# Down projection: operand loads separated from operand preparation, with deeper prefetch and a gradual preparation ramp

A Trainium2 kernel in Tile, reviewed for correctness before it was run.

## The reference

~~~python
import math
import jax, jax.numpy as jnp
from jax import lax
import numpy as np
D_MODEL = 1024
BATCH = 1
SEQ = 1024
DEPTH = 1
DEC_BATCH = 1
DEC_SEQ = 512
PAST_LEN = 128
MIX_WIDTH = D_MODEL
MLA_HEADS = 8
QK_NOPE = 64
QK_ROPE = 32
V_HEAD = 64
MLA_WIDTH = MLA_HEADS * V_HEAD
Q_LORA = 256
KV_LORA = 256
FNET_GROUPS = 4
FNET_WIDTH = MIX_WIDTH - MLA_WIDTH
FNET_GROUP_DIM = FNET_WIDTH // FNET_GROUPS
IN_COLS = Q_LORA + KV_LORA + QK_ROPE + FNET_WIDTH
D_FF = 2816
CONV_W = 3
ROPE_THETA = 10000.0
RMS_EPS = 1e-6
Q_BLOCK = 128
ATTN_SCALE = 1.0 / math.sqrt(QK_NOPE + QK_ROPE)
kernel_name = "hybrid_mla_fnet_convffn_encoder"
def rmsnorm(x, g):
    xf = x.astype(jnp.float32)
    out = xf * lax.rsqrt(jnp.mean(xf * xf, axis=-1, keepdims=True) + RMS_EPS)
    return (out * g.astype(jnp.float32)).astype(x.dtype)
def rope_tables(seq_len):
    pos = jnp.arange(seq_len, dtype=jnp.float32)
    inv_freq = ROPE_THETA ** (-jnp.arange(0, QK_ROPE, 2, dtype=jnp.float32) / QK_ROPE)
    ang = pos[:, None] * inv_freq[None, :]
    return jnp.cos(ang), jnp.sin(ang)
def apply_rope(x, cos, sin):
    xf = x.astype(jnp.float32)
    x1, x2 = jnp.split(xf, 2, axis=-1)
    out = jnp.concatenate([x1 * cos - x2 * sin, x2 * cos + x1 * sin], axis=-1)
    return out.astype(x.dtype)
def mla(c_q, c_kv, k_rope_raw, g_q, w_uq, g_kv, w_ukv):
    b, s, _ = c_q.shape
    cos, sin = rope_tables(s)
    q = (rmsnorm(c_q, g_q) @ w_uq).reshape(b, s, MLA_HEADS, QK_NOPE + QK_ROPE)
    q_nope = q[..., :QK_NOPE]
    q_rope = apply_rope(q[..., QK_NOPE:], cos[None, :, None, :], sin[None, :, None, :])
    kv = (rmsnorm(c_kv, g_kv) @ w_ukv).reshape(b, s, MLA_HEADS, QK_NOPE + V_HEAD)
    k_nope = kv[..., :QK_NOPE]
    v = kv[..., QK_NOPE:]
    k_rope = apply_rope(k_rope_raw, cos[None], sin[None])
    nb = s // Q_BLOCK
    qn_blk = q_nope.reshape(b, nb, Q_BLOCK, MLA_HEADS, QK_NOPE).transpose(1, 0, 2, 3, 4)
    qr_blk = q_rope.reshape(b, nb, Q_BLOCK, MLA_HEADS, QK_ROPE).transpose(1, 0, 2, 3, 4)
    def block(args):
        qn, qr = args
        scores = (jnp.einsum('bqhd,bkhd->bhqk', qn, k_nope, preferred_element_type=jnp.float32)
                  + jnp.einsum('bqhr,bkr->bhqk', qr, k_rope, preferred_element_type=jnp.float32)) * ATTN_SCALE
        probs = jax.nn.softmax(scores, axis=-1).astype(v.dtype)
        return jnp.einsum('bhqk,bkhd->bqhd', probs, v)
    out = lax.map(block, (qn_blk, qr_blk))
    return out.transpose(1, 0, 2, 3, 4).reshape(b, s, MLA_WIDTH)
def fourier_mix(u, w_fnet):
    b, s, _ = u.shape
    ug = u.reshape(b, s, FNET_GROUPS, FNET_GROUP_DIM).astype(jnp.float32)
    fr = jnp.fft.fftn(ug, axes=(1, 3), norm="ortho").real.astype(u.dtype)
    out = jnp.einsum('bsgc,gcd->bsgd', fr, w_fnet)
    return out.reshape(b, s, FNET_WIDTH)
def dwconv_centred(h, w, bias):
    s = h.shape[1]
    half = CONV_W // 2
    hp = jnp.pad(h, ((0, 0), (half, half), (0, 0)))
    out = bias
    for j in range(CONV_W):
        out = out + hp[:, j:j + s, :] * w[j]
    return out
def conv_ffn(h, w_gate, w_up, conv_w, conv_b, w_down):
    gate = dwconv_centred(h @ w_gate, conv_w, conv_b)
    act = jax.nn.gelu(gate, approximate=True) * (h @ w_up)
    return act @ w_down
def trunk(x, g_pre_mix, w_in, g_q, w_uq, g_kv, w_ukv, w_fnet, w_out, g_post_mix,
          g_pre_ffn, w_gate, w_up, conv_w, conv_b, w_down, g_post_ffn):
    for l in range(DEPTH):
        h = rmsnorm(x, g_pre_mix[l])
        p = h @ w_in[l]
        c_q = p[..., :Q_LORA]
        c_kv = p[..., Q_LORA:Q_LORA + KV_LORA]
        k_rope = p[..., Q_LORA + KV_LORA:Q_LORA + KV_LORA + QK_ROPE]
        f_in = p[..., Q_LORA + KV_LORA + QK_ROPE:]
        a = mla(c_q, c_kv, k_rope, g_q[l], w_uq[l], g_kv[l], w_ukv[l])
        f = fourier_mix(f_in, w_fnet[l])
        mix = jnp.concatenate([a, f], axis=-1) @ w_out[l]
        x = x + rmsnorm(mix, g_post_mix[l])
        h = rmsnorm(x, g_pre_ffn[l])
        x = x + rmsnorm(conv_ffn(h, w_gate[l], w_up[l], conv_w[l], conv_b[l], w_down[l]), g_post_ffn[l])
    return x
def setup_inputs(seed: int = 0) -> dict:
    key = jax.random.key(seed)
    ks = jax.random.split(key, 20)
    f32 = jnp.float32
    def nrm(k, shape, fan_in):
        return jax.random.normal(k, shape, f32) * (fan_in ** -0.5)
    def gain(k, dim):
        return 1.0 + 0.02 * jax.random.normal(k, (DEPTH, dim), f32)
    return {
        "x_prompt": jax.random.normal(ks[0], (BATCH, SEQ, D_MODEL), f32),
        "x_sample": jax.random.normal(ks[1], (DEC_BATCH, DEC_SEQ, D_MODEL), f32),
        "g_pre_mix": gain(ks[2], D_MODEL),
        "w_in": nrm(ks[3], (DEPTH, D_MODEL, IN_COLS), D_MODEL),
        "g_q": gain(ks[4], Q_LORA),
        "w_uq": nrm(ks[5], (DEPTH, Q_LORA, MLA_HEADS * (QK_NOPE + QK_ROPE)), Q_LORA),
        "g_kv": gain(ks[6], KV_LORA),
        "w_ukv": nrm(ks[7], (DEPTH, KV_LORA, MLA_HEADS * (QK_NOPE + V_HEAD)), KV_LORA),
        "w_fnet": nrm(ks[8], (DEPTH, FNET_GROUPS, FNET_GROUP_DIM, FNET_GROUP_DIM), FNET_GROUP_DIM),
        "w_out": nrm(ks[9], (DEPTH, MIX_WIDTH, D_MODEL), MIX_WIDTH),
        "g_post_mix": gain(ks[10], D_MODEL),
        "g_pre_ffn": gain(ks[11], D_MODEL),
        "w_gate": nrm(ks[12], (DEPTH, D_MODEL, D_FF), D_MODEL),
        "w_up": nrm(ks[13], (DEPTH, D_MODEL, D_FF), D_MODEL),
        "conv_w": nrm(ks[14], (DEPTH, CONV_W, D_FF), CONV_W),
        "conv_b": 0.01 * jax.random.normal(ks[15], (DEPTH, D_FF), f32),
        "w_down": nrm(ks[16], (DEPTH, D_FF, D_MODEL), D_FF),
        "g_post_ffn": gain(ks[17], D_MODEL),
    }
def reference(x_prompt, x_sample, g_pre_mix, w_in, g_q, w_uq, g_kv, w_ukv, w_fnet, w_out,
              g_post_mix, g_pre_ffn, w_gate, w_up, conv_w, conv_b, w_down, g_post_ffn):
    y_prompt = trunk(x_prompt, g_pre_mix, w_in, g_q, w_uq, g_kv, w_ukv, w_fnet, w_out, g_post_mix,
                     g_pre_ffn, w_gate, w_up, conv_w, conv_b, w_down, g_post_ffn)
    y_sample = trunk(x_sample, g_pre_mix, w_in, g_q, w_uq, g_kv, w_ukv, w_fnet, w_out, g_post_mix,
                     g_pre_ffn, w_gate, w_up, conv_w, conv_b, w_down, g_post_ffn)
    return (y_prompt, y_sample)
_drawn_inputs = setup_inputs
def setup_inputs(seed=0):
    import zlib
    import numpy as np
    out = dict(_drawn_inputs(seed))
    spreads = {}
    factors = {'g_pre_mix': 3.33,
     'g_q': 8.0,
     'g_kv': 8.0,
     'g_post_mix': 3.536,
     'g_pre_ffn': 3.388,
     'conv_b': 22.834,
     'g_post_ffn': 17.762}
    for name, (base, spread) in spreads.items():
        noise = np.random.default_rng([zlib.crc32(name.encode()), seed]).standard_normal(out[name].shape)
        drawn = base * np.exp(spread * noise) if base else spread * noise
        out[name] = __import__('jax').numpy.asarray(drawn.astype(out[name].dtype))
    for name, factor in factors.items():
        out[name] = (out[name] * factor).astype(out[name].dtype)
    return out
~~~

## The kernel before

This version passed the check below.

Parts that the change does not touch are left out, as marked.

~~~python
import math
from contextlib import ExitStack
import concourse.bass as bass
import concourse.tile as tile
from concourse import mybir
from concourse.masks import make_identity
from concourse._compat import with_exitstack
F32 = mybir.dt.float32
F32R = mybir.dt.float32r
AF = mybir.ActivationFunctionType
ALU = mybir.AluOpType
AX = mybir.AxisListType
PSUM = bass.MemoryType.PSUM
DRAM = bass.MemoryType.DRAM
P = 128
D = 1024
KT = D // P
S_LONG = 1024
S_SHORT = 512
HEADS = 8
NOPE = 64
ROPE = 32
LORA = 256
GROUPS = 4
D_FF = 2816
NJ = D_FF // P
EPS = 1e-6
ORDER = (7, 0, 1, 2, 3, 4, 5, 6)
ATTN_SCALE = 1.0 / math.sqrt(NOPE + ROPE)
NPG = 51
# ... lines 31 to 42 left out
):
# ... lines 44 to 46 left out
    sb = ctx.enter_context(tc.tile_pool(name="sb", bufs=1))
    psp = ctx.enter_context(tc.tile_pool(name="psp", bufs=1, space=PSUM))
    dr = ctx.enter_context(tc.tile_pool(name="dr", bufs=1, space=DRAM))
    uid = [0]
    def nm(base):
        uid[0] += 1
        return f"{base}_{uid[0]}"
    def pg(shape, dt, base):
        return sb.tile(shape, dt, tag="pg", bufs=NPG, name=nm(base))
    def small(base, n=1, bufs=8):
        return sb.tile([P, n], F32, tag=f"sm_{base}", bufs=bufs, name=nm(base))
    def ps1(base):
        return psp.tile([P, 512], F32, tag="ps", bufs=4, name=nm(base))
    def ps2(base):
        return psp.tile([P, 1024], F32, tag="ps2", bufs=2, name=nm(base))
    def f32(ap):
        return ap.bitcast(F32)
    mm = nc.tensor.matmul
    def load(dst, src):
        nc.sync.dma_start(dst, src)
    def store(dst, src):
# ... lines 68 to 79 left out
    ident = sb.tile([P, P], F32, name="ident")
    make_identity(nc, ident)
    sel = sb.tile([P, P], F32, name="sel")
    mhalf = sb.tile([P, 2], F32, name="mhalf")
    nc.vector.memset(mhalf, -0.5)
    mone = sb.tile([P, 1], F32, name="mone")
    nc.vector.memset(mone, -1.0)
    par = sb.tile([P, P], F32, name="par")
    first_row = {}
    def load_params(col, entries):
# ... lines 90 to 97 left out
        return col, row, rows
    def finish_params(col, row, rows):
        pt0 = ps1("pt0")
        nc.tensor.transpose(pt0[:, 0:row], rows[0:row, :], ident[0:row, 0:row])
        nc.vector.tensor_copy(par[:, col:col + row], pt0[:, 0:row])
    def param(key, i):
        c = first_row[key] + i
        return par[:, c:c + 1]
    def rstd(ss, n, cols=1):
        v = small("v", cols)
        nc.vector.tensor_scalar(out=v, in0=ss, scalar1=1.0 / n, scalar2=EPS, op0=ALU.mult, op1=ALU.add)
        r = small("r", cols)
        nc.gpsimd.tensor_tensor(out=r, in0=v, in1=mhalf[:, 0:cols], op=ALU.pow)
        return r
    def transposed_split(blocks, col, gcol, base):
        pt = ps1(base)
        for b in range(4):
# ... lines 115 to 119 left out
    def seq(x, y, S, tdft, name):
# ... lines 121 to 124 left out
        q.mixT = dr.tile([D, S], F32, name=f"mixT_{name}")
        q.x1 = dr.tile([S, D], F32, name=f"x1_{name}")
# ... lines 127 to 176 left out
    def in_products(w, hT, bs, outs, ks=range(KT)):
        for k in ks:
            wh, wl = w.t[k]
            for b, o in zip(bs, outs):
                s = slice(b * P, (b + 1) * P)
                for part, ww in ((0, wh), (0, wl), (1, wh)):
                    for i in range(2):
                        mm(o[i], hT[k][:, part, s], ww[:, i * 512:(i + 1) * 512],
                           start=(k == 0 and part == 0 and ww is wh), stop=(k == KT - 1 and part == 1))
    def pair_out(wide):
        if wide:
            t = ps2("pc")
# ... lines 189 to 255 left out
    def fourier_table(q, n, eng=None):
# ... lines 257 to 264 left out
        q.tab[n] = (th, tl)
    def fourier_operand(q, key):
        eh = pg([P, 2, 512], F32R, "eh")
        el = pg([P, 2, 512], F32R, "el")
# ... lines 269 to 275 left out
    def fourier_positions(q, g):
        H, Q = q.S // 2, q.S // 4
# ... lines 278 to 280 left out
        py = [ps1("py"), ps1("py")]
        def products(i, cols, terms, first, last):
            o = py[i][:, cols]
            for z, (key, j, n, m, tc) in enumerate(terms):
# ... lines 285 to 309 left out
    def fourier_channels(q, g, w, y):
        S, H, Q = q.S, q.S // 2, q.S // 4
# ... lines 312 to 337 left out
    def fourier_steps(q, w):
# ... lines 339 to 348 left out
        return steps
    def load_attention(ws, w, cols):
        for kt in range(2):
            raw = pg([P, HEADS, cols], F32, "wqkvr")
# ... lines 353 to 400 left out
    def attention_keys(q):
        S, C = q.S, q.C
# ... lines 403 to 427 left out
    def project_q(q, w, h):
        S = q.S
# ... lines 430 to 447 left out
    def scores(q, h, c, b, pr):
        S = q.S
# ... lines 450 to 476 left out
    def attention_finish(q, h, c, pa):
# ... lines 478 to 480 left out
        nc.vector.tensor_tensor(out=t[rows, :], in0=pa[rows, :], in1=t[rows, :], op=ALU.add)
        store(q.mixT[h * 64:(h + 1) * 64, c * 512:(c + 1) * 512], t[rows, :])
    def attention(seqs, w, late, hooks):
        units = [(q, h, c) for q in seqs for h in ORDER for c in range(q.C)]
        LAG = 4
        queue = []
        prev = None
        def weigh():
            q, h, c, kb, t, pa = queue.pop(0)
            values(q, h, kb, t, pa)
            if kb == q.KB - 1:
                attention_finish(q, h, c, pa)
        for i in range(len(units) + 1):
            cur = units[i] if i < len(units) else None
            if cur is None:
                while queue:
                    weigh()
                rest = late()
            prs = []
            pa = None
            after = units[i + 1] if i + 1 < len(units) else None
            for b in range(4):
                if cur is not None:
                    q, h, c = cur
                    for f in hooks.get((q.name, ORDER.index(h), c, b), ()):
                        f()
                    if q.C == 1:
# ... lines 508 to 513 left out
                    prs.append(pr)
                    if after is not None and after[2] == 0:
                        if b == 0:
                            project_q(after[0], w, after[1])
                        if b == 3 and after[1] % 2 == 1 and after[1] != ORDER[0]:
                            project_k(after[0], w, (after[1] + 1) // 2)
                        if b == 3 and after[1] == ORDER[0]:
                            attention_keys(after[0])
                            project_k(after[0], w, 0)
                if prev is not None:
                    q, h, c, ps = prev
                    per = q.KB // 4
                    for kb in range(b * per, (b + 1) * per):
                        t = transpose_p(q, ps, kb)
                        if pa is None:
                            pa = ps1("pa")
                        queue.append((q, h, c, kb, t, pa))
                        if len(queue) > LAG:
                            weigh()
                if cur is None and b == 0:
                    rest()
            prev = (*cur, prs) if cur is not None else None
        while queue:
            weigh()
    def load_wout(k):
        raw = pg([P, D], F32, "wor")
        load(raw, w_out[k * P:(k + 1) * P, :])
        return raw
    def prep_wout(raw, eng=None):
# ... lines 543 to 546 left out
    def broadcast_gain(g):
        t = pg([P, D], F32, "gb")
        load(t, g.to_broadcast([P, D]))
        return t
    def mix_load(q, c):
        raws = []
        for k in range(0, KT, 2):
            raw = pg([P, 2, 512], F32, "mtr")
            load(raw, q.mixT[k * P:(k + 2) * P, c * 512:(c + 1) * 512].rearrange("(k p) s -> p k s", p=P))
            raws.append(raw)
        return raws
    def mix_operands(raws):
        mt = []
        for k, raw in enumerate(raws):
            hi = pg([P, 2, 512], F32R, "mth")
            lo = pg([P, 2, 512], F32R, "mtl")
            split(hi, lo, raw, nc.vector if k % 2 else nc.gpsimd)
            mt += [(hi[:, 0], lo[:, 0]), (hi[:, 1], lo[:, 1])]
        return mt
    HALVES = (slice(0, 512), slice(512, 1024))
    def out_product(b, mt, w):
        s = slice(b * P, (b + 1) * P)
        pm = ps2("pm")
        for k in range(KT):
            ah, al = mt[k]
            wh, wl = w[k]
            for st, mv in ((ah, wh), (ah, wl), (al, wh)):
                for hs in HALVES:
                    mm(pm[:, hs], st[:, s], mv[:, hs], start=(k == 0 and st is ah and mv is wh), stop=(k == KT - 1 and st is al))
        return pm
    def out_finish(q, c, b, pm, gb):
        t0 = c * 512 + b * P
        xb = pg([P, D], F32, "xb")
        load(xb, q.x[t0:t0 + P, :])
        m = pg([P, D], F32, "m")
        ss = small("ss")
# ... lines 583 to 594 left out
    def transpose_h2(q, c, hb):
        for k in range(KT):
            q.h2[k][c] = transposed_split(hb, k * P, param("ffn", k), "h2T")
    def tt(eng, o, a, b, op):
        eng.tensor_tensor(out=o, in0=a, in1=b, op=op)
    def combine_left(a11, a12, a21, a22, base, eng):
        s12, s34 = pg([P, 2, 512], F32, base), pg([P, 2, 512], F32, base)
        n = a11.shape[1]
        s = [t[:, i, 0:n] for t in (s12, s34) for i in range(2)]
        tt(eng, s[0], a21, a22, ALU.add)
        tt(eng, s[1], s[0], a11, ALU.subtract)
        tt(eng, s[2], a11, a21, ALU.subtract)
        tt(eng, s[3], a12, s[1], ALU.subtract)
        return s12, s34
    def combine_right(b11, b12, b21, b22, base, eng, eng2=None):
        t12, t34 = pg([P, 2, 512], F32, base), pg([P, 2, 512], F32, base)
        tt(eng, t12[:, 0, :], b12, b11, ALU.subtract)
        tt(eng, t12[:, 1, :], b22, t12[:, 0, :], ALU.subtract)
        tt(eng2 or eng, t34[:, 0, :], b22, b12, ALU.subtract)
        tt(eng2 or eng, t34[:, 1, :], b21, t12[:, 1, :], ALU.subtract)
        return t12, t34
    def operand(src, base, eng):
        t = pg([P, 2, 512], F32R, base)
        split(t[:, 0, :], t[:, 1, :], src, eng)
        return t
    NPAIR = NJ // 2
    A11, A12, A22, S1, S2, S3, S4 = range(7)
    left = [dr.tile([7, P, 768], F32, name=f"left_{p}") for p in range(NPAIR)]
    def load_weight(w, j):
        raw = pg([P, KT, P], F32, "wr")
        load(raw, w[:, j * P:(j + 1) * P].rearrange("(k p) c -> p k c", p=P))
        return raw
    def convolve(g, t, j, S):
# ... lines 628 to 631 left out
    class ShortGateUp:
        AHEAD = 3
        def __init__(self, q):
            self.q = q
            self.order = [(kind, j) for j in range(NJ) for kind in "gu"]
            self.done = 0
            self.ready = {}
            self.pair = None
        def prepare(self, upto):
            while self.done < min(upto, len(self.order)):
                kind, j = key = self.order[self.done]
                raw = load_weight(w_gate if kind == "g" else w_up, j)
                hi = pg([P, KT, P], F32R, "wh")
                lo = pg([P, KT, P], F32R, "wl")
                split(hi, lo, raw, nc.vector if kind == "u" else nc.gpsimd)
                self.ready[key] = (hi, lo)
                self.done += 1
        def product(self, kind, j, o):
            self.prepare(self.order.index((kind, j)) + 1 + self.AHEAD)
            hi, lo = self.ready.pop((kind, j))
            for k in range(KT):
                for st, part in ((hi, 0), (hi, 1), (lo, 0)):
                    mm(o, st[:, k, :], self.q.h2[k][0][:, part, :], start=(k == 0 and st is hi and part == 0), stop=(k == KT - 1 and st is lo))
            return o
        def unit(self, j):
            S = self.q.S
# ... lines 658 to 663 left out
            pup = self.product("u", j, ps1("up"))
            tt(nc.vector, t, pup, t, ALU.mult)
            if j % 2:
                p, H, ta = j // 2, S // 2, self.pair
                s = combine_left(ta[:, 0, 0:H], ta[:, 1, 0:H], ta[:, 0, H:S], ta[:, 1, H:S], "sa", nc.vector)
                o = left[p].rearrange("i p c -> p i c")[:, :, 512:768]
                store_later(o[:, A11:A12 + 1, :], ta[:, :, 0:H])
                store_later(o[:, A22, :], ta[:, 1, H:S])
                store_later(o[:, S1:S2 + 1, :], s[0][:, :, 0:H])
                store_later(o[:, S3:S4 + 1, :], s[1][:, :, 0:H])
    class LongGateUp:
        def __init__(self, q):
# ... lines 676 to 678 left out
            self.t = None
        def left(self, kk, hb):
            a = []
            for c in range(2):
                t = pg([P, 2, 512], F32, "ha")
                for i in range(2):
                    k = kk + 4 * i
                    pt = ps1("h2T")
                    for b in range(4):
                        nc.tensor.transpose(pt[:, b * P:(b + 1) * P], hb[c][b][:, k * P:(k + 1) * P], ident)
                    if i:
                        nc.vector.tensor_scalar(out=t[:, i, :], in0=pt, scalar1=param("ffn", k), scalar2=None, op0=ALU.mult)
                    else:
                        nc.scalar.activation(t[:, i, :], pt, AF.Copy, scale=param("ffn", k))
                a.append(t)
            s12, s34 = combine_left(a[0][:, 0, :], a[0][:, 1, :], a[1][:, 0, :], a[1][:, 1, :], "hs", nc.vector)
            self.parts = ((A11, a[0][:, 0, :]), (A12, a[0][:, 1, :]), (A22, a[1][:, 1, :]),
                          (S1, s12[:, 0, :]), (S2, s12[:, 1, :]), (S3, s34[:, 0, :]), (S4, s34[:, 1, :]))
        def left_operands(self, kk, n):
            for i, src in self.parts[n]:
                self.a[i][kk] = operand(src, "hl", nc.vector if i % 2 else nc.gpsimd)
        def fetch(self, j):
            if j < NJ and j not in self.raw:
                self.raw[j] = load_weight(w_gate, j), load_weight(w_up, j)
        def weight_steps(self, j):
            if j >= NJ or j in self.w:
                return [lambda: None] * 7
            self.fetch(j)
            g, u = self.raw.pop(j)
            b11, b21, b12, b22 = [t.rearrange("p k c -> p (k c)")[:, h * 512:(h + 1) * 512] for t in (g, u) for h in range(2)]
            w = self.w[j] = {}
            box = {}
            def step(n):
                if n == "b11":
                    box["t"] = combine_right(b11, b12, b21, b22, "wt", nc.gpsimd)
                t12, t34 = box["t"]
                src = dict(b11=b11, t2=t12[:, 1, :], b21=b21, t1=t12[:, 0, :], t3=t34[:, 0, :], t4=t34[:, 1, :], b22=b22)[n]
                w[n] = operand(src, "wx", nc.vector if n in ("t1", "b22") else nc.gpsimd)
            return [lambda n=n: step(n) for n in ("b11", "t2", "b21", "t1", "t3", "t4", "b22")]
        def product(self, o, i, w, start, stop):
            for kk in range(4):
                a, s = self.a[i][kk], slice(kk * P, (kk + 1) * P)
                for wp, ap in ((0, 0), (0, 1), (1, 0)):
                    mm(o, w[:, wp, s], a[:, ap, :], start=(start and kk == 0 and wp == 0 and ap == 0), stop=(stop and kk == 3 and wp == 1), skip_group_check=True)
        def unit(self, j, before_last=None):
            S = self.q.S
            flush()
            if before_last is not None:
                before_last(2)
            nxt = self.weight_steps(j + 1)
            w = self.w.pop(j)
            x, y = ps1("mx"), ps1("my")
            um = pg([P, 2, 512], F32, "um")
            m1, u1 = um[:, 0, :], um[:, 1, :]
            g = pg([P, S], F32, "g")
            uu = pg([P, S], F32, "uu")
            self.product(x, A11, w["b11"], True, True)
            nc.scalar.copy(m1, x)
            nxt[0]()
            self.product(y, S2, w["t2"], True, True)
            tt(nc.vector, u1, y, m1, ALU.add)
            nxt[1]()
            self.product(x, A12, w["b21"], False, True)
            nc.scalar.copy(g[:, 0:512], x)
            nxt[2]()
            z = ps1("mz")
            self.product(z, S1, w["t1"], True, True)
            nxt[3]()
            self.product(y, S3, w["t3"], False, True)
            u2 = m1
            tt(nc.vector, u2, y, m1, ALU.add)
            tt(nc.vector, uu[:, 512:S], z, u2, ALU.add)
            nxt[4]()
            v = ps1("mv")
            self.product(v, A22, w["t4"], True, True)
            tt(nc.vector, g[:, 512:S], v, u2, ALU.add)
            nxt[5]()
            self.fetch(j + 2)
            if before_last is not None:
                before_last(4)
            self.product(z, S4, w["b22"], False, True)
            nxt[6]()
            if before_last is not None:
                before_last(8)
            t = pg([P, S], F32, "t")
            convolve(g, t, j, S)
            tt(nc.vector, uu[:, 0:512], z, u1, ALU.add)
            tt(nc.vector, t, uu, t, ALU.mult)
            if j % 2 == 0:
                self.t = t
                return
            p, t1, t2 = j // 2, self.t, t
            s = combine_left(t1[:, 0:512], t2[:, 0:512], t1[:, 512:S], t2[:, 512:S], "sa", nc.vector)
            o = left[p].rearrange("i p c -> p i c")[:, :, 0:512]
            store_later(o[:, A11, :], t1[:, 0:512])
            store_later(o[:, A12:A22 + 1, :], t2.rearrange("p (i c) -> p i c", i=2))
            store_later(o[:, S1:S2 + 1, :], s[0])
            store_later(o[:, S3:S4 + 1, :], s[1])
    class Down:
        AHEAD = 9
        ORDER = (
            (S1, "t1", True), (S2, "t2", True), (A22, "t4", True), (A11, (0, 0), True), (A12, (1, 0), False), (S3, "t3", True), (S4, (1, 1), True),
        )
        def __init__(self, short, long):
            self.rows = [(long, b * P, 512 + b * P) for b in range(4)] + [(short, b * P, 256 + b * P) for b in range(2)]
            self.keys = [(n, p) for n in range(7) for p in range(NPAIR)]
            self.done = 0
            self.ready = {}
            self.comb = {}
        def right(self, p, i, h):
            t = pg([P, 512], F32, "rb")
            j = 2 * p + i
            load(t, w_down[j * P:(j + 1) * P, h * 512:(h + 1) * 512])
            return t
        def right_operand(self, p, what):
            if not isinstance(what, str):
                return self.right(p, *what)
            if what == "t3":
                t, b = self.right(p, 1, 1), self.right(p, 0, 1)
                tt(nc.vector, t, t, b, ALU.subtract)
                return t
            if what == "t1":
                if p % 2 == 0:
                    self.comb[p // 2] = pg([P, 2, 512], F32, "tc")
                t = self.comb[p // 2][:, p % 2, :]
                tt(nc.vector, t, self.right(p, 0, 1), self.right(p, 0, 0), ALU.subtract)
                return t
            t = self.comb[p // 2][:, p % 2, :]
            tt(nc.vector, t, self.right(p, 1, 1 if what == "t2" else 0), t, ALU.subtract)
            return t
        def left_operand(self, i, ps, cols, base):
            n = cols.stop - cols.start
            shape = [P, len(ps), n]
            ra = pg(shape, F32, "r" + base)
            for z, p in enumerate(ps):
                load(ra[:, z, :], left[p][i, :, cols])
            hi, lo = pg(shape, F32R, base), pg(shape, F32R, base)
            split(hi, lo, ra, nc.vector)
            return hi, lo
        def prepare(self, upto):
            while self.done < min(upto, len(self.keys)):
                n, p = self.keys[self.done]
                i, what, _ = self.ORDER[n]
                if p % 2 == 0:
                    self.wide = self.left_operand(i, range(p, min(p + 2, NPAIR)), slice(0, 512), "aw")
                if p % 4 == 0:
                    self.narrow = self.left_operand(i, range(p, min(p + 4, NPAIR)), slice(512, 768), "an")
                w = operand(self.right_operand(p, what), "bw", nc.gpsimd)
                self.ready[n, p] = ([t[:, p % 2, :] for t in self.wide], [t[:, p % 4, :] for t in self.narrow], w)
                self.done += 1
        def products(self, o, b, ops, start, stop):
            wide, narrow, w = ops
            (ah, al), s = (wide, b) if b < 4 else (narrow, b - 4)
            s = slice(s * P, (s + 1) * P)
            for st, wp in ((ah, 0), (ah, 1), (al, 0)):
                mm(o, st[:, s], w[:, wp, :], start=(start and st is ah and wp == 0), stop=(stop and st is al), skip_group_check=True)
        def banks(self):
            wide = ps2("po2")
            return [ps1("po") for _ in range(4)] + [wide[:, 0:512], wide[:, 512:1024]]
        def halves(self, base):
            t = [pg([P, 2, 512], F32, base) for _ in range(3)]
            return [t[b // 2][:, b % 2, :] for b in range(6)]
        def run(self):
            self.junk = pg([P, D], F32, "junk")
            last = 6
            blocks = (4, 5, 0, 1, 2, 3)
            for n in range(last):
                if self.ORDER[n][2]:
                    bk = self.banks()
                for p in range(NPAIR):
                    self.prepare(n * NPAIR + p + 1 + self.AHEAD)
                    ops = self.ready.pop((n, p))
                    for b in range(6):
                        self.products(bk[b], b, ops, self.ORDER[n][2] and p == 0, p == NPAIR - 1)
                    flush()
                    if n == 5 and p % 2 == 0:
                        self.start_first(c11[p // 2], ss[p // 2])
                if n == 0:
                    m5 = self.halves("m5")
                    for b in range(6):
                        nc.scalar.copy(m5[b], bk[b])
                elif n == 1:
                    u1 = self.halves("u1")
                    for b in range(6):
                        nc.scalar.copy(u1[b], bk[b])
                elif n == 2:
                    m4 = self.halves("m4")
                    for b in range(6):
                        nc.scalar.copy(m4[b], bk[b])
                elif n == 3:
                    for b in range(6):
                        tt(nc.vector, u1[b], bk[b], u1[b], ALU.add)
                    for b in range(6):
                        for m in (m4, m5):
                            tt(nc.gpsimd, m[b], u1[b], m[b], ALU.add)
                elif n == 4:
                    self.gb = broadcast_gain(g_post_ffn)
                    c11, ss = self.halves("c11"), [small("ssd", 2) for _ in range(6)]
                    for b in range(6):
                        nc.scalar.copy(c11[b], bk[b])
                elif n == 5:
                    c2 = {}
                    for b in blocks:
                        c2[b] = pg([P, 2, 512], F32, "c2")
                        for i, m in enumerate((m4, m5)):
                            tt(nc.vector, c2[b][:, i, :], bk[b], m[b], ALU.add)
            self.prepare(len(self.keys))
            bk = self.banks()
            flush()
            xb = self.residual(blocks[0], 1)
            for i, b in enumerate(blocks):
                nxt = self.residual(blocks[i + 1], 1) if i < 5 else None
                for p in range(NPAIR):
                    self.products(bk[b], b, self.ready[last, p], p == 0, p == NPAIR - 1)
                    if p == 5:
                        self.finish_second(b, c2[b])
                self.finish_first(b, bk[b], m5[b], c11[b], ss[b], xb)
                xb = nxt
        def residual(self, b, i):
            q, t0 = self.rows[b][0], self.rows[b][i]
            xb = pg([P, D], F32, "x1")
            load(xb, q.x1[t0:t0 + P, :])
            return xb
        def finish_second(self, b, c):
            q, _, t0 = self.rows[b]
            c = c.rearrange("p i c -> p (i c)")
            xb = self.residual(b, 2)
            ss = small("ss")
            nc.scalar.activation(self.junk, c, AF.Square, accum_out=ss)
            tt(nc.gpsimd, c, c, self.gb, ALU.mult)
            r = rstd(ss, D)
            nc.vector.scalar_tensor_tensor(out=xb, in0=c, scalar=r, in1=xb, op0=ALU.mult, op1=ALU.add)
            store(q.y[t0:t0 + P, :], xb)
        def start_first(self, c, ss):
            nc.scalar.activation(self.junk[:, 0:512], c, AF.Square, accum_out=ss[:, 0:1])
            tt(nc.gpsimd, c, c, self.gb[:, 0:512], ALU.mult)
        def finish_first(self, b, po, u, c11, ss, xb):
            q, t0, _ = self.rows[b]
            c = pg([P, 512], F32, "c12")
            tt(nc.vector, c, po, u, ALU.add)
            nc.scalar.activation(self.junk[:, 0:512], c, AF.Square, accum_out=ss[:, 1:2])
            sa = small("ss")
            tt(nc.vector, sa, ss[:, 0:1], ss[:, 1:2], ALU.add)
            tt(nc.vector if b == 3 else nc.gpsimd, c, c, self.gb[:, 512:1024], ALU.mult)
            r = rstd(sa, D)
            for h, hs in ((c11, HALVES[0]), (c, HALVES[1])):
# ... lines 925 to 948 left out
    in_products(win, hT, (0,), first[0:1], (1,))
    prep_win(win, 2, raws[2], nc.gpsimd)
    for k in range(2):
        transpose_blocks(xs, k, (1,), hT[k])
        in_products(win, hT, (1,), first[1:2], (k,))
    for k in range(2, KT):
        transpose_blocks(xs, k, (0, 1), hT[k])
        if k + 1 < KT:
            prep_win(win, k + 1, raws[k + 1], nc.gpsimd if k % 2 else nc.vector)
        in_products(win, hT, (0, 1), first, (k,))
        if k in (2, 3):
# ... lines 960 to 963 left out
    prep_win_kr(win)
    load(sel, t_sel)
    rest = load_params(KT, [
        (("ffn",), g_pre_ffn[0], KT), (("q",), g_q[0], 2), (("kv",), g_kv[0], 2),
        (("w0", "w1", "w2"), conv_w.rearrange("i f -> (i f)"), 3 * NJ), (("cb",), conv_b[0], NJ),
    ])
    cs4 = pg([P, S_LONG], F32, "cs4")
    load(cs4, t_rope[2])
    prev = None
    fs = []
    def between0():
        wf.append(prep_fourier())
        for n in range(2):
            fourier_load(short, n)
            fourier_table(short, n, nc.vector if n % 2 else nc.gpsimd)
        for key in "sd":
            fourier_operand(short, (key, 0))
        fs.extend(fourier_steps(short, wf[0]))
    def between1():
# ... lines 983 to 995 left out
    for i, (q, c) in enumerate(chunks):
        if i + 1 < len(chunks):
            xs = load_x(*chunks[i + 1])
        cb = Blocks()
# ... lines 1000 to 1004 left out
        for b in blocks:
            o = pair_out(not (i == 0 and b == 2))
            in_products(win, hT, (b,), (o,))
            if b == 3 and i + 1 < len(chunks):
                nxt = [transpose_x1(xs, k) for k in range(2)]
            in_finish(q, c, b, o, cb)
            if b == 0 and i == 1:
                finish_params(*rest)
            if b == 0 and prev is not None:
                key_rope_finish(prev[0], prev[1], prev[3])
                transpose_c(*prev[:3])
            if b == 2 and i + 1 < len(chunks):
                norm_x(xs)
            if i == 2:
                between[b]()
        cur = hT
        if i + 1 < len(chunks):
            hT = nxt + [transpose_x1(xs, k) for k in range(2, KT)]
        else:
# ... lines 1024 to 1032 left out
    fourier_table(long, 2)
    for key in "eo":
        fourier_operand(long, key)
    attention_values(short, wa)
    key_rope_finish(prev[0], prev[1], prev[3])
# ... lines 1038 to 1044 left out
    project_k(short, wa, 0)
    project_q(short, wa, ORDER[0])
    gb1 = broadcast_gain(g_post_mix)
    wo = []
    hooks = {}
    def at(unit, f):
        hooks.setdefault(unit, []).append(f)
    box = {}
    raws = {}
    def wload(k):
        raws[k] = load_wout(k)
    def wsplit(k):
        wo.append(prep_wout(raws[k], nc.vector if k % 2 else nc.gpsimd))
    for k, load_at, split_at in (
        (0, (5, 0, 0), (5, 1, 2)), (1, (5, 1, 0), (6, 0, 2)), (2, (6, 1, 2), (7, 0, 0)), (3, (6, 1, 2), (7, 0, 1)),
# ... lines 1060 to 1066 left out
    at(("l", 7, 1, 3), lambda: box["mt"].extend(mix_operands(box["mr"][0:2])))
    gu_short, gu_long = ShortGateUp(short), LongGateUp(long)
    def mix_short():
        mt = box["mt"]
        mt += mix_operands(box["mr"][2:4])
        hb = box["hb"] = []
        for b in range(3):
            hb.append(out_block(short, 0, b, mt, wo, gb1))
            if b == 1:
                gu_short.prepare(2)
        return lambda: hb.append(out_block(short, 0, 3, mt, wo, gb1))
    attention((short, long), wa, mix_short, hooks)
    short.h2 = [[None] for _ in range(KT)]
    transpose_h2(short, 0, box["hb"])
    hb = ([], [])
    steps = {}
    steps[1] = [lambda: box.update(mr=mix_load(long, 0))]
    steps[2] = [lambda: box.update(mt=mix_operands(box["mr"]))]
    def blocks(c, bs):
        for b in bs:
            hb[c].append(out_block(long, c, b, box["mt"], wo, gb1))
    def last_block():
        raws = mix_load(long, 1)
        pm = out_product(3, box["mt"], wo)
        box["mt"] = mix_operands(raws)
        hb[0].append(out_finish(long, 0, 3, pm, gb1))
    steps[3] = [lambda: blocks(0, range(2))]
    steps[4] = [lambda: blocks(0, (2,)), last_block]
    steps[5] = [lambda: blocks(1, range(2))]
    steps[6] = [lambda: blocks(1, range(2, 4))]
    for kk in range(4):
        steps[8 + 3 * kk] = [lambda kk=kk: gu_long.left(kk, hb)]
        steps[9 + 3 * kk] = [lambda kk=kk: gu_long.left_operands(kk, slice(0, 4))]
        steps[10 + 3 * kk] = [lambda kk=kk: gu_long.left_operands(kk, slice(4, 7))]
    steps.setdefault(NJ - 2, []).append(lambda: gu_long.fetch(0))
    steps.setdefault(NJ - 1, []).extend([lambda: [f() for f in gu_long.weight_steps(0)], lambda: gu_long.fetch(1)])
    for j in range(NJ):
        for f in steps.get(j, ()):
            f()
        gu_short.unit(j)
    down = Down(short, long)
    for j in range(NJ):
        gu_long.unit(j, down.prepare if j == NJ - 1 else None)
    down.run()
def _tables():
    import numpy as np
    f4 = np.float32
    pos = np.arange(S_LONG, dtype=f4)
    inv = (f4(10000.0) ** (-np.arange(0, ROPE, 2, dtype=f4) / f4(ROPE))).astype(f4)
    ang = (pos[:, None] * inv[None, :]).astype(f4)
    cos, sin = np.cos(ang).T.astype(f4), np.sin(ang).T.astype(f4)
    one = np.ones((64, S_LONG), f4)
    rot = np.concatenate([cos, cos, -sin, sin])
    rope = np.stack([
        np.concatenate([rot, one]) * f4(ATTN_SCALE),
        np.concatenate([one, rot]) * f4(ATTN_SCALE),
        np.concatenate([rot, rot]),
    ]).astype(f4)
    r = np.arange(P)
    sel = (r[:, None] % 32 == r[None, :] % 32).astype(f4)
    a = 2 * np.pi * ((r[:, None] * r[None, :]) % P) / P
    dft = np.stack([np.cos(a), np.sin(a)]).astype(f4)
    out = [np.ascontiguousarray(rope), sel, dft]
    for S in (S_LONG, S_SHORT):
        H, Q = S // 2, S // 4
        n, j = np.arange(H), np.arange(Q)
        ae = 2 * np.pi * ((n[:, None] * j[None, :]) % H) / H
        ao = 2 * np.pi * ((n[:, None] * (2 * j + 1)[None, :]) % S) / S
        se = np.sin(ae)
        se[:, 0] = np.where(n % 2, -1.0, 1.0)
        odd = np.concatenate([np.cos(ao), np.sin(ao)], 1).reshape(H // P, P, H)
        if S == S_SHORT:
            even = np.concatenate([np.cos(ae), se], 1).reshape(H // P, P, H)
            t = np.stack([even, odd], 2)
        else:
            even = np.concatenate([np.cos(ae[:, 0::2]), se[:, 0::2], np.cos(ae[:, 1::2]), se[:, 1::2]], 1)[:Q].reshape(Q // P, P, H)
            t = np.concatenate([odd, even]).reshape(3, 2, P, H).transpose(0, 2, 1, 3)
        out.append(np.ascontiguousarray(t).astype(f4))
    return out
_INS = ['x_prompt', 'x_sample', 'g_pre_mix', 'w_in', 'g_q', 'w_uq', 'g_kv', 'w_ukv', 'w_fnet', 'w_out',
        'g_post_mix', 'g_pre_ffn', 'w_gate', 'w_up', 'conv_w', 'conv_b', 'w_down', 'g_post_ffn']
_TABLES = ['t_rope', 't_sel', 't_dft', 't_dft_l', 't_dft_s']
_OUTS = [((1, S_LONG, D), 'float32'), ((1, S_SHORT, D), 'float32')]
def kernel(**inputs):
# ... lines 1151 to 1156 left out
    arrays, args = {}, []
    feeds = [(n, _np.ascontiguousarray(inputs[n])) for n in _INS] + list(zip(_TABLES, _tables()))
    for name, a in feeds:
        arrays[f"in_{name}_dram"] = a
        args.append(nc.dram_tensor(f"in_{name}_dram", a.shape, _mybir.dt.from_np(a.dtype), kind="ExternalInput").ap())
    for i, (shape, dtype) in enumerate(_OUTS):
        dt = _mybir.dt.from_np(_np.dtype(dtype))
        args.append(nc.dram_tensor(f"out_{i}_dram", shape, dt, kind="ExternalOutput").ap())
    with _tile.TileContext(nc, schedule_with_timeline_sim=True) as tc:
        kernel_body(tc, *args)
    r = _run(nc, [arrays], core_ids=[0])
    return tuple(r.results[0][f"out_{i}_dram"] for i in range(len(_OUTS)))
~~~

## The change

The down projection used to load, combine and split each operand in one step, so DMA latency sat in front of the Vector and GpSimd work. The change adds a `fetch` stage that issues the DRAM loads of the activation combinations and `w_down` rows, and leaves `prepare` with only subtractions and hi/lo splits. `t1` and `t3` now load their two weight blocks with one DMA. In `run`, loads go two keys further ahead than preparation, and preparation ramps up over the first steps so that the first products start sooner.

~~~diff
--- before.py
+++ after.py
@@ -719,13 +719,13 @@
             for kk in range(4):
                 a, s = self.a[i][kk], slice(kk * P, (kk + 1) * P)
                 for wp, ap in ((0, 0), (0, 1), (1, 0)):
                     mm(o, w[:, wp, s], a[:, ap, :], start=(start and kk == 0 and wp == 0 and ap == 0), stop=(stop and kk == 3 and wp == 1), skip_group_check=True)
-        def unit(self, j, before_last=None):
+        def unit(self, j, down=None):
             S = self.q.S
             flush()
-            if before_last is not None:
-                before_last(2)
+            if down is not None:
+                down.prepare(2)
             nxt = self.weight_steps(j + 1)
             w = self.w.pop(j)
             x, y = ps1("mx"), ps1("my")
             um = pg([P, 2, 512], F32, "um")
@@ -753,14 +753,14 @@
             self.product(v, A22, w["t4"], True, True)
             tt(nc.vector, g[:, 512:S], v, u2, ALU.add)
             nxt[5]()
             self.fetch(j + 2)
-            if before_last is not None:
-                before_last(4)
+            if down is not None:
+                down.prepare(4)
             self.product(z, S4, w["b22"], False, True)
             nxt[6]()
-            if before_last is not None:
-                before_last(8)
+            if down is not None:
+                down.fetch(8)
             t = pg([P, S], F32, "t")
             convolve(g, t, j, S)
             tt(nc.vector, uu[:, 0:512], z, u1, ALU.add)
             tt(nc.vector, t, uu, t, ALU.mult)
@@ -781,50 +781,64 @@
         )
         def __init__(self, short, long):
             self.rows = [(long, b * P, 512 + b * P) for b in range(4)] + [(short, b * P, 256 + b * P) for b in range(2)]
             self.keys = [(n, p) for n in range(7) for p in range(NPAIR)]
-            self.done = 0
-            self.ready = {}
-            self.comb = {}
-        def right(self, p, i, h):
-            t = pg([P, 512], F32, "rb")
-            j = 2 * p + i
-            load(t, w_down[j * P:(j + 1) * P, h * 512:(h + 1) * 512])
-            return t
-        def right_operand(self, p, what):
-            if not isinstance(what, str):
-                return self.right(p, *what)
-            if what == "t3":
-                t, b = self.right(p, 1, 1), self.right(p, 0, 1)
-                tt(nc.vector, t, t, b, ALU.subtract)
-                return t
-            if what == "t1":
+            self.done = self.fetched = 0
+            self.raw, self.ready, self.comb = {}, {}, {}
+        def fetch(self, upto):
+            while self.fetched < min(upto, len(self.keys)):
+                n, p = key = self.keys[self.fetched]
+                i, what, _ = self.ORDER[n]
                 if p % 2 == 0:
-                    self.comb[p // 2] = pg([P, 2, 512], F32, "tc")
-                t = self.comb[p // 2][:, p % 2, :]
-                tt(nc.vector, t, self.right(p, 0, 1), self.right(p, 0, 0), ALU.subtract)
-                return t
-            t = self.comb[p // 2][:, p % 2, :]
-            tt(nc.vector, t, self.right(p, 1, 1 if what == "t2" else 0), t, ALU.subtract)
-            return t
-        def left_operand(self, i, ps, cols, base):
-            n = cols.stop - cols.start
-            shape = [P, len(ps), n]
-            ra = pg(shape, F32, "r" + base)
+                    self.raw["aw", n, p] = self.left(i, range(p, min(p + 2, NPAIR)), slice(0, 512), "raw")
+                if p % 4 == 0:
+                    self.raw["an", n, p] = self.left(i, range(p, min(p + 4, NPAIR)), slice(512, 768), "ran")
+                rows = w_down[2 * p * P:(2 * p + 2) * P, :].rearrange("(i p) c -> p i c", p=P)
+                if what == "t1":
+                    t = pg([P, 2, 512], F32, "rb")
+                    load(t, rows[:, 0, :].rearrange("p (h c) -> p h c", h=2))
+                elif what == "t3":
+                    t = pg([P, 2, 512], F32, "rb")
+                    load(t, rows[:, :, 512:1024])
+                else:
+                    j, h = what if not isinstance(what, str) else (1, 1 if what == "t2" else 0)
+                    t = pg([P, 512], F32, "rb")
+                    load(t, rows[:, j, h * 512:(h + 1) * 512])
+                self.raw["b", n, p] = t
+                self.fetched += 1
+        def left(self, i, ps, cols, base):
+            ra = pg([P, len(ps), cols.stop - cols.start], F32, base)
             for z, p in enumerate(ps):
                 load(ra[:, z, :], left[p][i, :, cols])
-            hi, lo = pg(shape, F32R, base), pg(shape, F32R, base)
+            return ra
+        def both(self, ra, base):
+            hi, lo = (pg(list(ra.shape), F32R, base) for _ in range(2))
             split(hi, lo, ra, nc.vector)
             return hi, lo
+        def right(self, n, p, what):
+            rb = self.raw.pop(("b", n, p))
+            if not isinstance(what, str):
+                return rb
+            if what == "t3":
+                tt(nc.vector, rb[:, 1, :], rb[:, 1, :], rb[:, 0, :], ALU.subtract)
+                return rb[:, 1, :]
+            if what == "t1" and p % 2 == 0:
+                self.comb[p // 2] = pg([P, 2, 512], F32, "tc")
+            t = self.comb[p // 2][:, p % 2, :]
+            if what == "t1":
+                tt(nc.vector, t, rb[:, 1, :], rb[:, 0, :], ALU.subtract)
+            else:
+                tt(nc.vector, t, rb, t, ALU.subtract)
+            return t
         def prepare(self, upto):
+            self.fetch(upto)
             while self.done < min(upto, len(self.keys)):
                 n, p = self.keys[self.done]
-                i, what, _ = self.ORDER[n]
                 if p % 2 == 0:
-                    self.wide = self.left_operand(i, range(p, min(p + 2, NPAIR)), slice(0, 512), "aw")
+                    self.wide = self.both(self.raw.pop(("aw", n, p)), "aw")
                 if p % 4 == 0:
-                    self.narrow = self.left_operand(i, range(p, min(p + 4, NPAIR)), slice(512, 768), "an")
-                w = operand(self.right_operand(p, what), "bw", nc.gpsimd)
+                    self.narrow = self.both(self.raw.pop(("an", n, p)), "an")
+                w = operand(self.right(n, p, self.ORDER[n][1]), "bw", nc.gpsimd)
                 self.ready[n, p] = ([t[:, p % 2, :] for t in self.wide], [t[:, p % 4, :] for t in self.narrow], w)
                 self.done += 1
         def products(self, o, b, ops, start, stop):
             wide, narrow, w = ops
@@ -845,9 +859,10 @@
             for n in range(last):
                 if self.ORDER[n][2]:
                     bk = self.banks()
                 for p in range(NPAIR):
-                    self.prepare(n * NPAIR + p + 1 + self.AHEAD)
+                    self.fetch(n * NPAIR + p + 3 + self.AHEAD)
+                    self.prepare(n * NPAIR + p + 1 + min(self.AHEAD, 4 + 2 * (n * NPAIR + p)))
                     ops = self.ready.pop((n, p))
                     for b in range(6):
                         self.products(bk[b], b, ops, self.ORDER[n][2] and p == 0, p == NPAIR - 1)
                     flush()
@@ -1105,9 +1120,9 @@
             f()
         gu_short.unit(j)
     down = Down(short, long)
     for j in range(NJ):
-        gu_long.unit(j, down.prepare if j == NJ - 1 else None)
+        gu_long.unit(j, down if j == NJ - 1 else None)
     down.run()
 def _tables():
     import numpy as np
     f4 = np.float32
~~~

## The check

The check is the build for the chip, then a run in the instruction-level simulator with its race detector on. The run must end, and the outputs must be finite and agree with the reference within bounds. The ways it can end:

A. it passes
B. a data race: two accesses to the same memory (SBUF, PSUM or DRAM) that nothing orders, a PSUM bank conflict among them
C. a semaphore race: a wait that different increments can meet, or an increment or clear that is not ordered with a wait and can change what the wait sees
D. deadlock or hang: instructions wait on each other for ever, whether the build finds the cycle, the simulator stops, or the run times out
E. NaN or inf turns up in an output or on the way
F. wrong values: finite, but they differ from the reference by more than the check allows
G. a read of memory that was never written or still holds another tile's data, or an access out of bounds
H. the build refuses the kernel: no space, an operand or instruction that the hardware rules do not allow, or a check of the builder such as low-precision accumulation
I. the chip stops the program with an error

## The review, before the run

**Least trusted: reads of `left` against the deferred stores.** The DRAM tiles `left[p]` are filled by `store_later`, and `flush()` issues those stores. The body of `store_later` is not shown. Its name and the explicit `flush()` calls indicate a pending list.

The long unit calls `flush()` first and queues its stores last. When unit j=21 returns, the stores of `left[10]`, columns 0:512, are therefore still pending. `down.run()` has no `flush()` before its first loads. The first one comes after the products of n=0, p=0.

- Before the change: `self.prepare(n * NPAIR + p + 1 + self.AHEAD)` at n=p=0 is `prepare(10)`, keys (0,0) to (0,9). The widest pair read is 8–9. The narrow read at p=8 takes `left[10]`, but only columns 512:768, which the short units stored long before. Key (0,10) came at p=1, after the flush. The margin was exactly zero.
- After the change: `self.fetch(n * NPAIR + p + 3 + self.AHEAD)` at n=p=0 is `fetch(12)`, keys (0,0) to (0,10) plus (1,0). Key (0,10) has p even, so it runs `self.left(i, range(10, 11), slice(0, 512), "raw")`. That loads `left[10][S1, :, 0:512]`, whose store has not been traced.

Tile derives dependencies from trace order. It sees a read followed by a write and makes the store wait for the load. No scheduling can repair that.

`left[10]` already exists through its narrow columns, so allocation does not object. The bytes of S1, columns 0:512, have never been written, and the simulator holds NaN there. Whatever the load brings would go through `both(...)` into `aw`, into the S1·t1 products of the four long blocks, and on into `m5`. The smaller `prepare(5)` does not help, because the load is already issued. Key (1,10) is fetched well after the flush, so one tile is affected.

**Calls inside the last unit.** `down.prepare(2)`, `down.prepare(4)` and `down.fetch(8)` touch at most `left[0..7]`. All of those were flushed by the start of unit 21. Safe.

**Slots of `pg` (51).**
- Steady state: 10 `bw`, 12 `aw`, at most 8 `an`, and about 4–5 raws. Adding 6 `tc`, `junk` and 3 `m5` gives about 45.
- End of n=5: 25 operands, 3 raws, and 17 of `m4`, `m5`, `c11`, `c2`, `junk` and `gb`, so 45.
- Start of `run`: 18 prepared tiles, 13 raws, `junk`, and 4 sources of pending stores, so 36.
- Start of the last unit: 28 `hl`, 7 `wx`, 1 `t`, 4 raws, 7 prepared tiles and 3 work tiles, so 50 even before the raws are freed.

No slot cycle appears.

**Layouts.** `t1` loads both halves of row block 0 and subtracts half 0 from half 1, as before. `t3` loads the right half of both row blocks and subtracts block 0 from block 1, as before. `t2` reads (1,1), `t4` reads (1,0), and the plain cases read `(j, h)` unchanged. The final wide group has one element and the final narrow group three. `p % 2` and `p % 4` stay inside them.

**Bookkeeping.** `prepare` calls `fetch(upto)` first, so every `raw.pop` finds its key. The ramp prepares 5, 8, 11, then 13 keys, always past the key popped. At idx 65 `fetch(77)` has loaded everything. The name `left` inside the method resolves to the outer list, not to the method.

**PSUM and semaphores.** Bank use is unchanged: four `ps` plus two double-bank `ps2`, eight banks in all. Start and stop flags are unchanged. Tile generates all waits.

**Numerics.** The arithmetic is the same apart from the unwritten operand. If internal DRAM were zero instead of NaN, the result would be finite and wrong.

The fault is an unwritten DRAM read. The remaining doubt is whether it is reported as that read or as the NaN it delivers.

A 9%, B 3%, C 1%, D 3%, E 27%, F 6%, G 48%, H 2%, I 1%

Forecast: G

## The result

The version produced NaN or inf.

~~~text
NonfiniteError: left_10_84 has 65536 nan elements, 100%
~~~

## The repair

A later version passed the same check. Against the failing version:

~~~diff
--- before.py
+++ after.py
@@ -753,18 +753,19 @@
             self.product(v, A22, w["t4"], True, True)
             tt(nc.vector, g[:, 512:S], v, u2, ALU.add)
             nxt[5]()
             self.fetch(j + 2)
             if down is not None:
                 down.prepare(4)
             self.product(z, S4, w["b22"], False, True)
             nxt[6]()
             if down is not None:
+                down.prepare(6)
                 down.fetch(8)
             t = pg([P, S], F32, "t")
             convolve(g, t, j, S)
             tt(nc.vector, uu[:, 0:512], z, u1, ALU.add)
             tt(nc.vector, t, uu, t, ALU.mult)
             if j % 2 == 0:
                 self.t = t
                 return
             p, t1, t2 = j // 2, self.t, t
@@ -854,20 +855,21 @@
             return [t[b // 2][:, b % 2, :] for b in range(6)]
         def run(self):
             self.junk = pg([P, D], F32, "junk")
             last = 6
             blocks = (4, 5, 0, 1, 2, 3)
             for n in range(last):
                 if self.ORDER[n][2]:
                     bk = self.banks()
                 for p in range(NPAIR):
-                    self.fetch(n * NPAIR + p + 3 + self.AHEAD)
-                    self.prepare(n * NPAIR + p + 1 + min(self.AHEAD, 4 + 2 * (n * NPAIR + p)))
+                    at = n * NPAIR + p
+                    self.fetch(at + 3 + self.AHEAD if at else NPAIR - 1)
+                    self.prepare(at + 1 + min(self.AHEAD, 6 + 2 * at))
                     ops = self.ready.pop((n, p))
                     for b in range(6):
                         self.products(bk[b], b, ops, self.ORDER[n][2] and p == 0, p == NPAIR - 1)
                     flush()
                     if n == 5 and p % 2 == 0:
                         self.start_first(c11[p // 2], ss[p // 2])
                 if n == 0:
                     m5 = self.halves("m5")
                     for b in range(6):
~~~

## Which parts matter

Each of these was run through the same check:

- only the part of the repair at lines 762 to 762 (from `down.fetch(8)`) of the failing version: produced NaN or inf, as before
- only the part of the repair at lines 863 to 864 (from `self.fetch(n * NPAIR + p + 3 + self.AHEAD)`) of the failing version: passed the check

## Why

**The fault.** The last long unit, j = 21, queues the stores of `left[10]`, columns 0:512, as its final act:

`store_later(o[:, S1:S2 + 1, :], s[0])`

It calls `flush()` at its start and not after these stores. `down.run()` follows, and in its first trip this line comes before any `flush()`:

`self.fetch(n * NPAIR + p + 3 + self.AHEAD)`

With n = p = 0 and `AHEAD = 9` this is `fetch(12)`. `NPAIR` is 11, so the keys are (0,0) to (0,10) and then (1,0). Key (0,10) has an even p, so it runs:

`self.raw["aw", n, p] = self.left(i, range(p, min(p + 2, NPAIR)), slice(0, 512), "raw")`

That loads `left[10][S1, :, 0:512]`. Tile takes dependencies from the order in which the code issues accesses. A load issued first and a store issued second make the store wait for the load, so the load meets bytes nothing has written, and the simulator keeps NaN there.

The message fits. It names `left_10`, and 65536 is 128 × 512, one such load; the whole tile has 7 × 128 × 768 = 688128 elements. At 100%, none of the wide columns of that slice had been written. The short units had written only columns 512:768. The `A11` store has the same size, but the run with only the `run` lines repaired passes, so the unit's own values are not the source.

The version before the change stopped exactly one key short of the fault, with none to spare. The first call in its `run` was `prepare(10)`, which ends at key (0,9). At p = 8 it read `left[10]`, but only in the narrow columns. Key (0,10) came in the next trip, after `flush()`.

**The repair.** The deciding line is:

`self.fetch(at + 3 + self.AHEAD if at else NPAIR - 1)`

In the first trip it fetches up to 10 keys in all, (0,0) to (0,9). The trip then runs `flush()`, which issues the pending stores. The second trip fetches up to 13 keys in all, so the load of key (0,10) now follows the store in code order and Tile makes it wait. This cures the fault; it does not merely silence the check.

The run of lines 863 to 864 alone passed, which puts the cure in that part. That part also changes the ramp from 4 to 6. By the code the ramp has no share: `prepare(5)` or `prepare(7)` in the first trip stops well before key (0,10). The fetch line without the ramp change was not run.

`down.prepare(6)` in the last unit has nothing to do with the fault. With that line alone the NaN stayed, and the keys it reaches, up to (0,5), read only pairs whose stores had been flushed.

A `flush()` in front of the first fetch in `run` should also restore the order (not run).

**Not settled.** The body of `store_later` is left out, so that it holds the stores back until `flush()` is inferred from the names and from the runs. The message does not say which of the seven slices was read; S1 follows from counting the keys. Whether the tool spoke at the load itself or at a later use is not printed.

## On a chip

Yes, by the code: the load is ordered ahead of the store, so a chip would read whatever that DRAM region held, and unless the right bytes happened to be there already the S1·t1 product of pair 10 would be wrong. That product goes into `m5`, which feeds columns 512:1024 of every long row, and the row norm then carries the error over the whole row. No chip run is shown; this rests on the code's order.

## The review in hindsight

The review named the cause, the tile, the slice and the path to the NaN, and then chose G, with E at 27%. The step that decided the cause was right: "After the change: `self.fetch(n * NPAIR + p + 3 + self.AHEAD)` at n=p=0 is `fetch(12)`", set against the old version, of which it said "The margin was exactly zero".

The letter went wrong in "The fault is an unwritten DRAM read. The remaining doubt is whether it is reported as that read or as the NaN it delivers." That left the tool's behaviour open, although the review had already written "the simulator holds NaN there".

The declaration `left = [dr.tile([7, P, 768], F32, name=f"left_{p}") for p in range(NPAIR)]` gives each pair its own named tile, and the narrow columns of `left[10]` were already stored. No earlier tile was in play, and the load would meet the NaN that the simulator keeps in float32 DRAM bytes that nothing has written. That points to E.

## What to carry to other kernels

When a change moves loads earlier, count the furthest key of the first trip and check it against every store that a deferred queue still holds at that point. Under Tile a load issued before the store of the same bytes is not delayed; the store waits for the load instead. A prefetch distance that was safe may have had no key to spare, as here, so even one more key can cross it. In this simulator a never-written part of a float32 DRAM tile already in use showed up as NaN, not as a refused read.
